# A change to a kernel

A Trainium2 kernel in raw Bass. Each change is traced through the code before it is run; then its result is given, and at the end why.

## The inputs

From the reference program:

~~~python
D_MODEL = 1024
BATCH = 1
SEQ = 256
DEPTH = 2
CHUNK = 64
CONV_CH = 512
CONV_WIDTH = 3
GLA_HEADS = 4
GLA_DK = 64
GLA_DV = 128
GLA_KW = GLA_HEADS * GLA_DK
GLA_VW = GLA_HEADS * GLA_DV
GATE_RANK = 16
GATE_NORMALIZER = 16.0
GATE_LOG_MIN = -1.0
MIX_WIDTH = CONV_CH + GLA_VW
IN_WIDTH = 3 * CONV_CH + 2 * GLA_KW + 2 * GLA_VW + GATE_RANK
IN_SPLITS = (
    CONV_CH,
    2 * CONV_CH,
    3 * CONV_CH,
    3 * CONV_CH + GLA_KW,
    3 * CONV_CH + 2 * GLA_KW,
    3 * CONV_CH + 2 * GLA_KW + GLA_VW,
    3 * CONV_CH + 2 * GLA_KW + 2 * GLA_VW,
)
D_FF = 2816
N_EXPERTS = 8
TOP_K = 2
D_FF_EXPERT = 2816
N_DENSE = (DEPTH + 1) // 2
N_MOE = DEPTH // 2
DEEPNORM_ALPHA = (2.0 * DEPTH) ** 0.25
DEEPNORM_BETA = (8.0 * DEPTH) ** -0.25
LN_EPS = 1e-5
RMS_EPS = 1e-6
N_A = DEPTH // 2
N_B = DEPTH - N_A
PLE_DIM = 256
FOX_HEADS = 16
FOX_HEAD_DIM = D_MODEL // FOX_HEADS
FOX_IN = 3 * D_MODEL + FOX_HEADS
FOX_GATE_BIAS = 3.0
MLA_HEADS = 16
QK_NOPE_DIM = 128
BLOCK_Q = 128
def setup_inputs(seed=0):
    out = dict(first_inputs(seed))
    for name, value in second_inputs(seed + 1).items():
        if name != "x":
            out[name + "_2"] = value
    return out
def setup_inputs(seed=0):
    import zlib
    import numpy as np
    out = dict(_drawn_inputs(seed))
    spreads = {}
    factors = {'gk_b': 8.0,
     'gla_norm_w': 5.828,
     'ple_b_gate_2': 8.0,
     'fox_b_f_2': 44.576,
     'mla_q_norm_2': 8.0,
     'kv_norm_2': 8.0}
    for name, (base, spread) in spreads.items():
        noise = np.random.default_rng([zlib.crc32(name.encode()), seed]).standard_normal(out[name].shape)
        drawn = base * np.exp(spread * noise) if base else spread * noise
        out[name] = __import__('jax').numpy.asarray(drawn.astype(out[name].dtype))
    for name, factor in factors.items():
        out[name] = (out[name] * factor).astype(out[name].dtype)
    return out
~~~

## The kernel

This version passes the check below. Parts that the changes do not touch are left out, as marked.

~~~python
from contextlib import ExitStack
from functools import partial
import numpy as np
import concourse.bass as bass
from concourse import mybir
F32 = mybir.dt.float32
F32R = mybir.dt.float32r
U32 = mybir.dt.uint32
ALU = mybir.AluOpType
ACT = mybir.ActivationFunctionType
AX = mybir.AxisListType
P = 128
S = 256
T = S // P
D = 1024
# ... lines 16 to 35 left out
EXPERTS = 8
# ... lines 37 to 56 left out
RING = 6
# ... lines 58 to 121 left out
    half = ROPE // 2
# ... lines 123 to 159 left out
        new.free, new.src = self.free + e.get("free", 0), self.src + e.get("src", 0)
# ... lines 161 to 163 left out
def stages():
    plan = [("start", 0), ("ada", 0)]
# ... lines 166 to 183 left out
def build(nc, I, out):
    plan = stages()
    tallies = [Tally()]
    for kind, _ in plan:
        tallies.append(tallies[-1].after(kind))
    steps = [(kind, arg, t, plan[max(i - 1, 0)][0]) for i, ((kind, arg), t) in enumerate(zip(plan, tallies))]
    def woven(i):
        kinds = [plan[j][0] if j < len(plan) else None for j in range(i, i + 4)]
        if kinds[0] == "ln" and kinds[1] == "trs8":
            return i + 1
        if kinds[0] == "ln" and kinds[1:3] == ["mod", "trs8"]:
# ... lines 195 to 200 stand in the diff
    def split_in_tail(i):
        return plan[i][0] == "ffn" and plan[i + 2][0] == "trs8" and plan[i + 3][0] in ("fox", "ple")
    def split_early(i):
        kind, _, n, _ = steps[i + 1]
        if kind in ("gla", "fox", "out1", "out2", "ple", "ffn"):
            return kind, n
        return None, None
    with ExitStack() as ctx:
        def sb(name, cols, dt=F32, rows=P):
            return ctx.enter_context(nc.sbuf_tensor(name, [rows, cols], dt))
        def sem(name):
            return ctx.enter_context(nc.semaphore(name))
        G = ctx.enter_context(nc.psum_tensor("G", [P, 2, 512], F32))
        TB = ctx.enter_context(nc.psum_tensor("TB", [P, 2, 512], F32))
        A = ctx.enter_context(nc.psum_tensor("A", [P, 4, 512], F32))
# ... lines 216 to 225 left out
        small = sb("small", 296)
# ... lines 227 to 230 left out
        crowded = sb("crowded", 1, U32)
# ... lines 232 to 237 left out
        def split_tensor(name, cols, at):
# ... lines 239 to 241 left out
        pick = split_tensor("pick", 2 * S, pack_at)
# ... lines 243 to 252 left out
        l_hi = [sb(f"l_hi{j}", 1024, F32R) for j in range(2)]
        l_lo = [sb(f"l_lo{j}", 1024, F32R) for j in range(2)]
# ... lines 255 to 264 left out
        def C(name):
            a, b = CONST_COLS[name]
            return con[:, a:b]
# ... lines 268 to 279 left out
        src = area(4096, T, D)
# ... lines 281 to 341 left out
        condT = small[:, 60:68]
        one = small[0:1, 68:69]
        c_row = hbuf[0:1, :]
        nmax = small[:, 76:78]
        rsum = small[:, 80:112].rearrange("p (t h) -> p t h", t=T)
        rinv = small[:, 112:144].rearrange("p (t h) -> p t h", t=T)
        logit = small[:, 144:160].rearrange("p (t e) -> p t e", t=T)
# ... lines 349 to 354 stand in the diff
        idxf = small[:, 184:200].rearrange("p (t e) -> p t e", t=T)
        route = small[:, 200:216].rearrange("p (t e) -> p t e", t=T)
        rtmp = small[:, 216:232].rearrange("p (t e) -> p t e", t=T)
        slotid = rtmp
        slot_w = small[:, 248:250]
        member = small[:, 232:248].rearrange("p (t e) -> p t e", t=T)
        amax = small[:, 256:272].rearrange("p (i h) -> p i h", i=PROBS)
# ... lines 362 to 366 left out
        acc_free = sem("acc_free")
        down_used = sem("down_used")
        act_ready = sem("act_ready")
        dve_ready = sem("dve_ready")
        pool_ready = sem("pool_ready")
        src_ready = sem("src_ready")
        dve_step = sem("dve_step")
# ... lines 374 to 443 left out
        moe_lo = sem("moe_hidden_lo_ready")
        moe_packed = sem("moe_packed_out_ready")
# ... lines 446 to 451 stand in the diff
        moe_back = sem("moe_put_back_ready")
        moe_picked = sem("moe_pick_ready")
        moe_gathered = sem("moe_gathered")
        moe_u_hi = sem("moe_u_hi_ready")
        moe_u_lo = sem("moe_u_lo_ready")
        moe_cleared = sem("moe_sum_cleared")
        moe_src_hi = sem("moe_src_hi_ready")
        moe_src_lo = sem("moe_src_lo_ready")
# ... lines 460 to 492 left out
        def raw_loads(at):
# ... lines 494 to 496 left out
            j = same.index(at)
            loads = [16 * (2 if PIECES[b][0] == "both" else 1) for b in same[j % ring::ring]]
            return sum(loads[:j // ring + 1]), sum(loads)
        def linear_bank(c, b):
            return (TB if c % 2 else G)[:, b, :]
        def gla_bank(c, b):
# ... lines 503 to 508 stand in the diff
            return divmod(i, groups)
        def bank_filled(vcols):
# ... lines 511 to 524 left out
        def _(sp):
# ... lines 526 to 693 left out
        def _(pe):
# ... lines 695 to 705 left out
            def mm(o, lhsT, rhs, start, stop):
                return nc.tensor.matmul(o, lhsT, rhs, start=start, stop=stop, skip_group_check=True)
            def tok(t):
                return slice(t * P, (t + 1) * P)
# ... lines 710 to 766 left out
            def keep_clock(count, bank, cols=512):
                for _ in range(count):
                    mm(bank[:, 0:cols], ident, con[:, 0:cols], True, True)
# ... lines 770 to 848 left out
            def run(n, units, walk, past, first_of, last_of, fresh_acc):
# ... lines 850 to 896 left out
                def step(j, c):
# ... lines 898 to 905 left out
            def run_dense(n, second_half, latent):
# ... lines 907 to 952 left out
                def down_product(j, c):
                    if j == 0:
                        pe.wait_ge(acc_free, n.free)
# ... lines 956 to 997 left out
                def step(j, c):
# ... lines 999 to 1007 left out
            def run_packed(n):
# ... lines 1009 to 1042 left out
                def turn_picks(p):
                    for e in range(2):
                        for t in range(T):
                            last = nc.tensor.transpose(TB[:, 1, tok(2 * e + t)],
                                                       pick[:, t * S + e * P:t * S + e * P + P].bitcast(F32), ident)
                    last.then_inc(moe_back_turned, 1)
# ... lines 1049 to 1058 stand in the diff
                    pe.wait_ge(moe_packed, 2 * p + e + 1)
                    pe.wait_ge(moe_packed_lo, 2 * p + e + 1)
                    if t and bank == 2 * e:
                        pe.wait_ge(moe_added, 2 * (2 * p + e) + 1)
                    for half in range(2):
                        cols = slice(half * 512, half * 512 + 512)
                        back = put_back[:, e * S + t * P:e * S + t * P + P]
                        mm(A[:, bank + half, :], back, packed_hi[:, cols], True, False)
                        last = mm(A[:, bank + half, :], back, packed_lo[:, cols], False, True)
                    last.then_inc(moe_scattered, 1)
                def gather(p, j):
                    if j == 0:
                        pe.wait_ge(moe_picked, p + 1)
# ... lines 1072 to 1092 stand in the diff
                        up_piece(p, "gate", e, u, q, 0)
                def ups(p, e, u):
                    unit = p * 2 * UNITS + e * UNITS + u
                    if unit:
# ... lines 1097 to 1112 stand in the diff
                            if u in (1, 2) and (p or e):
                                scatter(*((p, 0) if e else (p - 1, 1)), u - 1, 0 if e else 2)
                            if e == 0 and u == 3:
# ... lines 1116 to 1214 left out
            for index, (kind, arg, n, before) in enumerate(steps):
# ... lines 1216 to 1287 left out
                elif kind == "gla":
# ... lines 1289 to 1310 left out
                    def running_sums(t):
                        if t:
                            pe.wait_ge(gla_dec_ready, arg + 1)
                        bank = A[:, 1 - t, :]
# ... lines 1315 to 1343 left out
                    def heads_out(t):
                        pe.wait_ge(gla_state, 2 * arg + t + 1)
                        bank = A[:, 1 - t, :]
# ... lines 1347 to 1358 left out
                    def conv_sum(t):
# ... lines 1360 to 1366 left out
                        mm(o, C("shift2"), proj[:, t, C_H:C_H + CONV], False, True).then_inc(gla_conv, 1)
# ... lines 1368 to 1398 left out
                    if n.free:
                        pe.wait_ge(acc_free, n.free)
                    low_product()
                    linear(n, 6, uhv, ulv, 2, open_banks(n), gla_bank, g_done, True, between=between)
                elif kind in ("out1", "out2"):
                    pe.wait_ge(t_evac, n.tg)
                    pe.wait_ge(acc_free, n.free)
# ... lines 1406 to 1419 left out
                elif kind == "moe":
                    pe.wait_ge(t_evac, n.tg)
                    pe.wait_ge(dve_ready, n.dve)
# ... lines 1423 to 1426 left out
                    with pe.Else():
                        pe.wait_ge(acc_free, n.free)
                        pe.drain().then_inc(moe_used, RING)
                        with pe.Fori(0, PAIRS) as i:
                            run_all(n, i)
                elif kind == "router":
# ... lines 1433 to 1435 left out
                    for k in range(KD):
                        cols = slice(k * EXPERTS, (k + 1) * EXPERTS)
                        last = mm3(G[0:EXPERTS, n.g % 2, 0:S], rout_hi[:, cols], rout_lo[:, cols], uhv[:, k, :], ulv[:, k, :],
                                   k == 0, k == KD - 1)
                    last.then_inc(g_done, 1)
                    pe.wait_ge(g_read, n.g + 1)
                    for t in range(T):
# ... lines 1443 to 1448 stand in the diff
                        open_g(g)
                        last = mm(G[:, g % 2, 0:EXPERTS], C("tri"), member[:, t, :], True, t == 0)
                        if t:
                            mm(G[:, g % 2, 0:EXPERTS], ones, member[:, 0, :], False, True)
# ... lines 1453 to 1458 stand in the diff
                    wv = slot(n.w, KD, KVLORA + ROPE)
                    pe.wait_ge(acc_free, n.free)
# ... lines 1461 to 1464 left out
                elif kind == "kvturn":
                    pe.wait_ge(dve_ready, steps[KV_AT][2].dve + 3)
                    transposes(n.tg, [ckv[:, t, tok(k)] for k in range(2) for t in range(T)])
                    transposes(n.tg + 1, [krd[:, t, :] for t in range(T)])
                elif kind == "fox":
                    pe.wait_ge(t_evac, n.tg)
                    def gate_products(c, q):
                        if (c, q) == (1, 3):
                            pe.wait_ge(gate_lo_ready, 1)
                            pe.wait_ge(s_attn, 64)
                            pe.wait_ge(acc_free, n.free)
# ... lines 1476 to 1483 left out
                        if (c, q) == (3, 3):
                            pe.wait_ge(dve_ready, n.dve + 2)
# ... lines 1486 to 1499 left out
                elif kind == "mla":
# ... lines 1501 to 1503 left out
                    pe.wait_ge(acc_free, n.free)
# ... lines 1505 to 1522 left out
                    pe.wait_ge(dve_ready, n.dve + 3)
# ... lines 1524 to 1532 left out
                elif kind == "ple":
# ... lines 1534 to 1538 left out
                    pe.wait_ge(acc_free, n.free)
# ... lines 1540 to 1548 left out
        def _(act):
            act.dma_start(c_row, I["c"]).then_inc(s_c, 16)
            act.dma_start(x, I["x"][0].rearrange("(t p) c -> p t c", p=P)).then_inc(s_x, 16)
            step = [0]
            def link(ins):
                step[0] += 1
                ins.then_inc(act_step, 1)
                act.wait_ge(act_step, step[0])
            def evac(tg, dst, cols=4 * P, rows=P, func=ACT.Copy, scale=1.0):
                act.wait_ge(t_done, tg + 1)
                nc.scalar.activation(flat(dst), TB[0:rows, tg % 2, 0:cols], func, scale=scale).then_inc(t_evac, 1)
            def log_gate(g, dst, cols):
# ... lines 1561 to 1563 left out
                nc.scalar.activation(dst, dst, ACT.Ln, bias=1.0).then_inc(act_ready, 1)
            def sum_squares(g, t, h, cols, junk, signal):
                ins = nc.scalar.activation(junk, G[:, g % 2, h * cols:(h + 1) * cols], ACT.Square,
                                           accum_out=ssq[:, t, h:h + 1])
                if signal:
                    ins.then_inc(act_ready, 1)
            def attention(tg0, max0):
                for i in range(GROUPS + 2):
                    if i >= 2:
                        evac(tg0 + i - 2, pbT[:, i % 2])
                    if i < GROUPS:
# ... lines 1575 to 1581 left out
                        last.then_inc(act_ready, 1)
# ... lines 1583 to 1598 left out
            def gather_rows(group, bank):
# ... lines 1600 to 1602 left out
                nc.scalar.activation(ada_rows[:, :], bank, ACT.Copy).then_inc(ada_rows_ready, 1)
            def rounder(n, past, third_free, by_tile=False):
                def piece(j, c, q):
# ... lines 1606 to 1628 left out
                    nc.scalar.activation(to[:, :], raw, ACT.Copy).then_inc(hi_ready, 1)
                return piece
            def run_packed(n):
                def round_piece(p, at):
                    raw, full, _, _ = raw_piece(n, at)
                    loaded, per_pair = raw_loads(at)
                    act.wait_ge(full, p * per_pair + loaded)
                    nc.scalar.activation(w_hi[at % RING][:, :], raw, ACT.Copy).then_inc(hi_ready, 1)
                def silu(p, e, u, bank, cols):
# ... lines 1638 to 1640 left out
                    nc.scalar.activation(sg[:, 0:cols], G[:, bank, 0:cols], ACT.Silu).then_inc(moe_silu, 1)
                def turned(p, e, u):
# ... lines 1643 to 1645 left out
                    nc.scalar.activation(hth[:, 0:cols], TB[:, unit % 2, 0:cols], ACT.Copy).then_inc(moe_hi, 1)
                def back(p):
# ... lines 1648 to 1650 left out
                    nc.scalar.activation(put_back[:, :], TB[:, 1, :], ACT.Copy) \
                        .then_inc(moe_back, 1)
                def outputs(p, e):
                    if p or e:
                        act.wait_ge(moe_scattered, 2 * (2 * p + e))
                    nc.scalar.activation(packed_hi[:, :], A[:, 2 * e:2 * e + 2, :].rearrange("p h c -> p (h c)"), ACT.Copy) \
                        .then_inc(moe_packed, 1)
# ... lines 1658 to 1664 stand in the diff
                    act.wait_ge(moe_used, p * PAIR + at + 1)
                    if kind == "gate" and q == 3:
                        silu(p, e, u, 0, WCOLS)
# ... lines 1668 to 1697 left out
            def run_all(n, i):
                def round_piece(at):
                    raw, full, _, _ = raw_piece(n, at)
# ... lines 1701 to 1703 left out
                    nc.scalar.activation(w_hi[at % RING][:, :], raw, ACT.Copy).then_inc(hi_ready, 1)
                def behind(at):
# ... lines 1706 to 1708 left out
                    act.wait_ge(moe_used, i * PAIR + (at + 1 + RING))
# ... lines 1710 to 1730 left out
            def run_dense(n, tail):
                piece = dense_rounder(n)
                def silu(c, t):
                    act.wait_ge(g_done, c * 2 + (n.g + t + 1))
                    nc.scalar.activation(sgt[:, t, :], G[:, t, 0:FU], ACT.Silu).then_inc(act_ready, 1)
                def turned(j, c):
                    act.wait_ge(t_done, c + (n.tg + 1))
                    nc.scalar.activation(hth[:, :], TB[:, (n.tg + j) % 2, :], ACT.Copy).then_inc(act_ready, 1)
                def turned_tile(t):
# ... lines 1740 to 1742 left out
                    nc.scalar.activation(hth[:, :].rearrange("p (f s) -> p f s", f=2)[at],
                                         TB[:, tg % 2, :].rearrange("p (f s) -> p f s", f=2)[at], ACT.Copy) \
                        .then_inc(act_ready, 1)
                def step(j, c):
# ... lines 1747 to 1773 left out
            def read_bank(g, dst, cols):
                act.wait_ge(g_done, g + 1)
                nc.scalar.activation(flat(dst), G[:, g % 2, 0:cols], ACT.Copy).then_inc(g_read, 1)
# ... lines 1777 to 1784 left out
            for index, (kind, arg, n, before) in enumerate(steps):
# ... lines 1786 to 1830 left out
                elif kind == "gla":
# ... lines 1832 to 1837 left out
                    def exponentials(t):
                        act.wait_ge(gla_cum, T * arg + t + 1)
                        bank = A[:, 1 - t, :]
# ... lines 1841 to 1945 left out
        def _(pool):
# ... lines 1947 to 1977 left out
            def link(ins):
                steps_done[0] += 1
                ins.then_inc(pool_step, 1)
                pool.wait_ge(pool_step, steps_done[0])
# ... lines 1982 to 2001 left out
            for index, (kind, arg, n, _) in enumerate(steps):
# ... lines 2003 to 2006 left out
                elif kind == "ln":
# ... lines 2008 to 2011 left out
                    pool.wait_ge(src_ready, n.src + (4 if folded else 2))
# ... lines 2013 to 2031 left out
        def _(dve):
            V = nc.vector
            step = [0]
            def link(ins):
                step[0] += 1
                ins.then_inc(dve_step, 1)
                dve.wait_ge(dve_step, step[0])
# ... lines 2039 to 2044 left out
            def log_sigmoid(g, scratch, cols, a):
                dve.wait_ge(act_ready, a)
                V.scalar_tensor_tensor(out=scratch, in0=G[:, g % 2, 0:cols], scalar=0.0, in1=scratch,
                                       op0=ALU.min, op1=ALU.subtract).then_inc(g_read, 1)
                dve.wait_ge(g_read, g + 1)
            def mean_eps(t, width, size, a):
                dve.wait_ge(act_ready, a)
                V.tensor_scalar(ve[:, t, 0:width], ssq[:, t, 0:width], 1.0 / size, RMS_EPS,
                                ALU.mult, ALU.add).then_inc(dve_ready, 1)
# ... lines 2054 to 2061 left out
            def attention(n, g0, tg0, max0, fox):
                banks = bank_filled(FOX_D if fox else VH)
                mask = con[:, CONST_COLS["open"][0]:CONST_COLS["causal"][1]]
                for i in range(GROUPS + 4):
                    if i < GROUPS:
# ... lines 2067 to 2072 left out
                        bank = G[:, (g0 + i) % 2].rearrange("p (h s) -> p h s", h=len(heads))
                        shut = (mask if t else C("causal")).unsqueeze(1).to_broadcast([P, len(heads), cols])
                        if fox:
                            V.tensor_tensor(part, bank, shut, ALU.add).then_inc(g_read, 1)
                        else:
                            V.scalar_tensor_tensor(out=part, in0=bank, scalar=float((NOPE + ROPE) ** -0.5), in1=shut,
                                                   op0=ALU.mult, op1=ALU.add).then_inc(g_read, 1)
# ... lines 2080 to 2085 left out
                dve.wait_ge(acc_free, n.free + len(banks))
            def weighted(n, at, t, b, fox):
# ... lines 2088 to 2091 left out
                V.tensor_tensor((src if fox else src2)[:, t, b * 512:(b + 1) * 512].rearrange("p (h d) -> p h d", h=size),
                                A[:, 2 * t + b if fox else b, :].rearrange("p (h d) -> p h d", h=size),
                                rinv[:, t, heads].unsqueeze(2).to_broadcast([P, size, width]), ALU.mult) \
                    .then_inc(acc_free, 1)
            def linear_rest(n, c, q, slots=range(6)):
                at = q % 2
                dve.wait_ge(hi_ready, n.lo + 4 * c + q + 1)
                V.tensor_tensor(l_lo[at][:, :], wide[(n.w + slots[c]) % RW][:, q * 1024:(q + 1) * 1024],
                                l_hi[at][:, :].bitcast(F32), ALU.subtract).then_inc(lo_ready, 1)
            def add_rows(l, group, banks, js=range(4)):
                for j in js:
# ... lines 2103 to 2106 left out
                    V.tensor_tensor(dst, banks[j % len(banks)], dst, ALU.add).then_inc(ada_read, 1)
# ... lines 2108 to 2118 left out
            def resters(n, units, past, by_tile=False):
                def piece(j, c, q):
# ... lines 2121 to 2126 left out
                        count = down_pieces(c, q - 4, units)
                        if by_tile and j == units - 1:
                            to = q - 4
# ... lines 2130 to 2135 stand in the diff
                    V.scalar_tensor_tensor(out=xt, in0=xt, scalar=mv[:, t, 0:1], in1=lnp[:, 0:D],
                                           op0=ALU.subtract, op1=ALU.mult).then_inc(x_centred, 1)
                else:
                    dve.wait_ge(x_centred, T * layer + t + 1)
                    V.scalar_tensor_tensor(out=xt, in0=xt, scalar=rstd[:, t, 0:1], in1=lnp[:, D:2 * D],
                                           op0=ALU.mult, op1=ALU.add).then_inc(x_ready, 1)
            def run_packed(n):
                def rest(p, at):
                    dve.wait_ge(hi_ready, n.lo + p * PAIR + at + 1)
                    V.tensor_tensor(w_lo[at % RING][:, :], raw_piece(n, at)[0], w_hi[at % RING][:, :].bitcast(F32),
                                    ALU.subtract).then_inc(lo_ready, 1)
# ... lines 2147 to 2151 left out
                def turned(p, e, u):
# ... lines 2153 to 2155 left out
                    V.tensor_tensor(htl[:, 0:cols], TB[:, unit % 2, 0:cols], hth[:, 0:cols].bitcast(F32),
                                    ALU.subtract).then_inc(moe_lo, 1)
                def add(p, e, t, bank):
# ... lines 2159 to 2163 left out
                    else:
                        V.tensor_tensor(moe_sum[:, t, :], moe_sum[:, t, :], acc, ALU.add).then_inc(moe_added, 1)
                def picks(p):
                    for e in range(2):
                        col = 2 * p + e
                        for t in range(T):
                            last = V.tensor_scalar(pick[:, t * S + e * P:t * S + e * P + P], C("slots"),
                                                   slotid[:, t, col:col + 1], None, ALU.is_equal)
                    last.then_inc(moe_picked, 1)
                def slot_weights(p):
# ... lines 2174 to 2180 stand in the diff
                    V.tensor_tensor(packed_lo[:, :], A[:, 2 * e:2 * e + 2, :].rearrange("p h c -> p (h c)"),
                                    packed_hi[:, :].bitcast(F32), ALU.subtract).then_inc(moe_packed_lo, 1)
# ... lines 2183 to 2189 stand in the diff
                    if kind == "gate" and q == 3 and unit_before(e, u):
                        turned(p, *unit_before(e, u))
                    if kind == "up" and q == 1 and u in (1, 2) and (p or e):
                        add(*((p, 0) if e else (p - 1, 1)), u - 1, 0 if e else 2)
# ... lines 2194 to 2201 left out
                    if kind == "both" and q == 3:
                        product(p, e, u, G[:, 1, FU:2 * FU], FU)
                        if e and p < PAIRS - 1:
                            gathered(p + 1, 0)
                            slot_weights(p + 1)
                    if kind == "down" and e == 1 and u == UNITS - 2:
                        if q == 1:
                            turned(p, 1, UNITS - 1)
                        if q < 3 and p < PAIRS - 1:
                            gathered(p + 1, q + 1)
# ... lines 2212 to 2230 stand in the diff
                    add(PAIRS - 1, 1, t, 2 - 2 * t)
                dve.wait_ge(moe_added, 4 * PAIRS)
            def run_all(n, i):
                def rest(at):
                    dve.wait_ge(hi_ready, i * PAIR + (n.lo + at + 1))
                    V.tensor_tensor(w_lo[at % RING][:, :], raw_piece(n, at)[0], w_hi[at % RING][:, :].bitcast(F32),
                                    ALU.subtract).then_inc(lo_ready, 1)
# ... lines 2238 to 2250 left out
                def behind(at):
# ... lines 2252 to 2254 left out
                    dve.wait_ge(moe_used, i * PAIR + (at + 1 + RING))
# ... lines 2256 to 2274 left out
            def run_dense(n, tail, after_first, dense):
                piece = resters(n, NU, 0, True)
                def product(c, t):
                    dve.wait_ge(act_ready, c * 3 + (n.act + t + 1))
                    V.tensor_tensor(hid[:, 0, t, :], sgt[:, t, :], G[:, t, FU:2 * FU], ALU.mult).then_inc(g_read, 1)
                def turned(j, c):
                    dve.wait_ge(act_ready, c * 3 + (n.act + 3))
                    V.tensor_tensor(htl[:, :], TB[:, (n.tg + j) % 2, :], hth[:, :].bitcast(F32), ALU.subtract) \
                        .then_inc(t_evac, 1)
                def turned_tile(t):
                    tg = n.tg + NU - 1 + t
                    dve.wait_ge(act_ready, n.act + 3 * NU + t)
                    at = (slice(None), slice(None), slice(t * P, (t + 1) * P))
                    V.tensor_tensor(htl[:, :].rearrange("p (f s) -> p f s", f=2)[at],
                                    TB[:, tg % 2, :].rearrange("p (f s) -> p f s", f=2)[at],
                                    hth[:, :].rearrange("p (f s) -> p f s", f=2)[at].bitcast(F32),
                                    ALU.subtract).then_inc(t_evac, 1)
                def step(j, c):
# ... lines 2293 to 2333 left out
            def lower_half(kind, n, i, groups, before=None):
# ... lines 2335 to 2338 left out
                dve.wait_ge(act_ready, n.act + i + 1)
                V.tensor_tensor(lo[at], TB[:, (n.tg + i) % 2, :].rearrange("p (k s) -> p k s", k=4),
                                hi[at].bitcast(F32), ALU.subtract).then_inc(t_evac, 1)
            def modulate(t, row):
                link(V.scalar_tensor_tensor(out=src[:, t, :], in0=mod[:, row + 1, :], scalar=1.0, in1=x[:, t, :],
                                            op0=ALU.add, op1=ALU.mult))
                V.tensor_tensor(src[:, t, :], src[:, t, :], mod[:, row, :], ALU.add).then_inc(src_ready, 1)
            def folded(n, t, row):
# ... lines 2347 to 2350 left out
                V.scalar_tensor_tensor(out=src[:, t, :], in0=src[:, t, :], scalar=rstd[:, t, 0:1], in1=mod[:, row, :],
                                       op0=ALU.mult, op1=ALU.add).then_inc(src_ready, 2)
# ... lines 2353 to 2381 left out
                V.tensor_scalar(ve[:, t, 0:1], mv[:, t, 1:2], (4.0 if arg[0] == "half" else 1.0) * LN_EPS, None,
                                ALU.add).then_inc(dve_ready, 1)
# ... lines 2384 to 2390 left out
            def woven_norm(index, arg, n, before):
# ... lines 2392 to 2403 left out
                step = 1 if row is None else 2
# ... lines 2405 to 2448 left out
            for index, (kind, arg, n, before) in enumerate(steps):
# ... lines 2450 to 2463 left out
                elif kind == "gla":
# ... lines 2465 to 2479 left out
                    def masked(f):
                        dve.wait_ge(gla_scores, 2 * arg + f + 1)
                        V.tensor_tensor(stm[:, f], A[:, f, :].rearrange("p (h i) -> p h i", h=HEADS),
                                        C("cum").unsqueeze(1).to_broadcast([P, HEADS, P]), ALU.mult).then_inc(gla_masked, 1)
# ... lines 2484 to 2498 left out
                    def mean_square(t):
                        dve.wait_ge(gla_squares, T * arg + t + 1)
                        V.tensor_scalar(ve[:, t, 0:HEADS], ssq[:, t, 0:HEADS], 1.0 / DV, RMS_EPS,
                                        ALU.mult, ALU.add).then_inc(dve_ready, 1)
# ... lines 2503 to 2588 left out
                elif kind == "ln":
                    for t in range(T):
# ... lines 2591 to 2593 left out
                        if t:
                            V.tensor_copy(nmax[0:1, 0:1], mv[0:1, 0, 0:1]).then_inc(acc_free, 1)
# ... lines 2596 to 2598 left out
                    dve.wait_ge(src_ready, n.src + 2)
                elif kind == "ffn":
                    run_dense(n, partial(early_rest, index + 2) if split_in_tail(index) else None, partial(latent, steps[KV_AT][2]) if index == KV_AT + 2 else None,
                              arg == "dense")
# ... lines 2603 to 2611 stand in the diff
                            late_norm(1, part // 2, part % 2)
                        with dve.Fori(0, PAIRS) as i:
                            run_all(n, i)
                elif kind in ("out1", "out2"):
# ... lines 2616 to 2621 left out
                    for p in range(2, 4 * chunks):
# ... lines 2623 to 2625 left out
                        V.tensor_tensor(lo[:, :], wide[(n.w + c) % RW][:, q * 1024:(q + 1) * 1024], hi[:, :].bitcast(F32),
                                        ALU.subtract).then_inc(lo_ready, 1)
                        if arg[0] == "w_out":
                            between(c, q)
                elif kind in ("trs8", "trs16"):
                    groups = 4 if kind == "trs16" else 2
                    if index not in tied:
                        for i in range(T * groups):
                            if i == (0 if before == "kvdown" else groups):
                                early_rest(index, 0)
                                if before == "kvdown":
                                    early_rest(index, 1)
                            lower_half(kind, n, i, groups, before)
# ... lines 2639 to 2648 stand in the diff
                    V.tensor_copy(small[:, 144:160], G[:, (n.g + 1) % 2, 0:T * EXPERTS]).then_inc(g_read, 1)
                    dve.wait_ge(g_read, n.g + 2)
                    V.max(top8[:, 0, :], logit[:, 0, :])
                    link(V.max(top8[:, 1, :], logit[:, 1, :]))
                    V.tensor_tensor(gap, top8[:, :, 1], top8[:, :, 0], ALU.subtract).then_inc(dve_ready, 1)
                    V.max_index(idx8[:, 0:8], top8[:, 0, :], logit[:, 0, :])
                    link(V.max_index(idx8[:, 8:16], top8[:, 1, :], logit[:, 1, :]))
                    link(V.tensor_copy(small[:, 184:200], idx8[:, :]))
                    for t in range(T):
                        last = V.tensor_scalar(rtmp[:, t, :], C("experts"), idxf[:, t, 1:2], None, ALU.is_equal)
                    link(last)
                    for t in range(T):
                        last = V.scalar_tensor_tensor(out=member[:, t, :], in0=C("experts"), scalar=idxf[:, t, 0:1],
# ... lines 2662 to 2688 stand in the diff
                            at = 4 * c + 2 * b
                            return V.tensor_scalar(flat(fqT[:, at:at + 2, :]), linear_bank(c, b), FOX_D ** -0.5, None,
                                                   ALU.mult)
# ... lines 2692 to 2699 left out
                    def gate_terms(c, q):
                        if (c, q) == (3, 1):
                            dve.wait_ge(act_ready, n.act + 1)
                            for t in range(T):
                                V.scalar_tensor_tensor(out=fls[:, t, :], in0=A[:, t, 0:FOX_H], scalar=0.0, in1=flt[:, t, :],
                                                       op0=ALU.min, op1=ALU.subtract).then_inc(dve_ready, 1)
                    V.memset(ncT, 0.0).then_inc(gate_cleared, 1)
                    dve.wait_ge(gate_hi_ready, 1)
                    V.tensor_tensor(fgate_lo[:, :], fgate_raw, fgate_hi[:, :].bitcast(F32), ALU.subtract).then_inc(gate_lo_ready, 1)
# ... lines 2709 to 2712 left out
                elif kind == "mla":
# ... lines 2714 to 2734 left out
                    V.tensor_copy(nmax[0:1, 0:1], rstd[0:1, 0, 0:1]).then_inc(dve_ready, 1)
# ... lines 2736 to 2762 left out
~~~

## The check

Each version is built for the chip and then run in the instruction-level simulator with its race detector on. The run must end, and the outputs must be finite and agree with the reference within bounds. A version can fail by a data race, a semaphore race, a deadlock, NaN or inf, wrong values, a read of memory that it has not written, or a refusal by the build. The simulator fills memory that was never written with NaN and refuses most reads of bytes that still belong to an earlier tile.

## Change 1, to the kernel above

~~~diff
--- before.py
+++ after.py
@@ -195,6 +195,7 @@
             return i + 2
         return None
     KV_AT = [kind for kind, _ in plan].index("kvdown")
+    MOE_AT = [kind for kind, _ in plan].index("moe")
     tied = {woven(i): i for i in range(len(plan)) if woven(i)}
     def late_half(i):
         return i in tied and plan[i + 1][0] in ("ffn", "ple")
@@ -349,6 +350,7 @@
         logit_T = hbuf[0:EXPERTS, 0:S]
         top8 = small[:, 160:176].rearrange("p (t e) -> p t e", t=T)
         gap = small[:, 176:178]
+        fullest = small[:, 272:273]
         e2 = small[:, 178:180]
         w1 = small[:, 180:182]
         w2 = small[:, 182:184]
@@ -446,6 +448,7 @@
         moe_scattered = sem("moe_scattered")
         moe_added = sem("moe_added")
         moe_packed_lo = sem("moe_packed_out_lo_ready")
+        moe_routed = sem("moe_routing_weights_ready")
         moe_slot_sum = sem("moe_slot_weights_summed")
         moe_slot_w = sem("moe_slot_weights_ready")
         moe_back_turned = sem("moe_put_back_turned")
@@ -503,6 +506,8 @@
             return (G if c % 2 else TB)[:, b, :]
         def ada_loads(l, i):
             return 10 * l + i // RD + 1
+        def gather_bank(j):
+            return 2 * (j % 2)
         def turn_order(i, groups, before):
             if before == "gla":
                 return i % T, groups - 1 - i // T
@@ -1049,10 +1054,13 @@
                 def slot_weights(p):
                     if p:
                         pe.wait_ge(moe_silu, p * 2 * UNITS - 1)
+                    else:
+                        pe.wait_ge(moe_routed, 1)
+                    bank = G[:, 0, :] if p else TB[:, 1, :]
                     for e in range(2):
                         for t in range(T):
                             col = 2 * p + e
-                            last = mm(G[:, 0, e:e + 1], pick[:, t * S + e * P:t * S + e * P + P].bitcast(F32),
+                            last = mm(bank[:, e:e + 1], pick[:, t * S + e * P:t * S + e * P + P].bitcast(F32),
                                       route[:, t, col:col + 1], t == 0, t == 1)
                     last.then_inc(moe_slot_sum, 1)
                 def scatter(p, e, t, bank):
@@ -1072,21 +1080,25 @@
                         if p:
                             pe.wait_ge(moe_added, 2 * (2 * p - 1))
                     for half, evacuated, at in ((l_hi, moe_u_hi, 0), (l_lo, moe_u_lo, 1)):
-                        if p or j:
-                            pe.wait_ge(evacuated, 4 * p + j)
+                        if p or j >= 2:
+                            pe.wait_ge(evacuated, 4 * p + (j if p else j - 1))
+                        if p == 0 and j == 0 and at:
+                            pe.wait_ge(moe_src_lo, T)
+                        bank = at if p else gather_bank(j) + at
                         for cc in range(2):
                             for t in range(T):
-                                last = mm(A[:, at, cc * S:(cc + 1) * S], half[t][:, tok(2 * j + cc)],
+                                last = mm(A[:, bank, cc * S:(cc + 1) * S], half[t][:, tok(2 * j + cc)],
                                           pick[:, t * S:(t + 1) * S], t == 0, t == 1)
                         last.then_inc(moe_gathered, 1)
-                    if j == 0:
+                    if j == 0 and p:
                         slot_weights(p)
                 def gates(p, e, u):
                     unit = p * 2 * UNITS + e * UNITS + u
                     if e == 0 and u == 0:
                         pe.wait_ge(moe_u_hi, 4 * (p + 1))
                         pe.wait_ge(moe_u_lo, 4 * (p + 1))
-                        pe.wait_ge(moe_slot_w, p + 1)
+                        if p:
+                            pe.wait_ge(moe_slot_w, p + 1)
                     if unit:
                         pe.wait_ge(moe_silu, unit)
                     for q in range(4):
@@ -1097,16 +1109,15 @@
                         pe.wait_ge(moe_product, unit)
                     for q in range(4):
                         up_piece(p, "up", e, u, q, 1)
-                pe.wait_ge(acc_free, n.free)
-                keep_clock(6, A[:, 3, :])
                 pe.wait_ge(moe_src_hi, T)
-                pe.wait_ge(moe_src_lo, T)
                 for j in range(4):
                     gather(0, j)
                 for p in range(PAIRS):
                     for e in range(2):
                         for u in range(UNITS - 1):
                             gates(p, e, u)
+                            if (p, e, u) == (0, 0, 0):
+                                slot_weights(0)
                             before = unit_before(e, u)
                             if before:
                                 turn(p, *before)
@@ -1443,6 +1454,8 @@
                         last = nc.tensor.transpose(G[:, (n.g + 1) % 2, t * EXPERTS:(t + 1) * EXPERTS], logit_T[:, tok(t)],
                                                    ident[0:EXPERTS, 0:EXPERTS])
                     last.then_inc(g_done, 1)
+                    pe.wait_ge(acc_free, n.free)
+                    keep_clock(2, A[:, 3, :])
                     pe.wait_ge(dve_ready, n.dve + 2)
                     for t in range(T):
                         g = n.g + 2 + t
@@ -1453,6 +1466,7 @@
                             mm(G[:, g % 2, EXPERTS:2 * EXPERTS], ones, member[:, 0, :], True, False)
                             last = mm(G[:, g % 2, EXPERTS:2 * EXPERTS], ones, member[:, 1, :], False, True)
                         last.then_inc(g_done, 1)
+                    keep_clock(2, A[:, 3, :])
                 elif kind == "kvdown":
                     pe.wait_ge(t_evac, n.tg)
                     wide_ready(n.w)
@@ -1658,7 +1672,8 @@
                 def gathered(p, j):
                     act.wait_ge(moe_gathered, 8 * p + 2 * j + 1)
                     nc.scalar.activation(uh[:, :].rearrange("p (e k s) -> p k e s", e=2, k=KD)[:, 2 * j:2 * j + 2],
-                                         A[:, 0, :].rearrange("p (k e s) -> p k e s", k=2, e=2), ACT.Copy) \
+                                         A[:, 0 if p else gather_bank(j), :].rearrange("p (k e s) -> p k e s", k=2, e=2),
+                                         ACT.Copy) \
                         .then_inc(moe_u_hi, 1)
                 def behind(p, at):
                     kind, e, u, q = PIECES[at]
@@ -2130,6 +2145,24 @@
                     dve.wait_ge(hi_ready, past * 6 + count + n.lo)
                     V.tensor_tensor(w_lo[to][:, :], raw, w_hi[to][:, :].bitcast(F32), ALU.subtract).then_inc(lo_ready, 1)
                 return piece
+            def source_low(t):
+                dve.wait_ge(moe_src_hi, t + 1)
+                V.tensor_tensor(l_lo[t][:, :], src[:, t, :], l_hi[t][:, :].bitcast(F32), ALU.subtract) \
+                    .then_inc(moe_src_lo, 1)
+            def route_weights(n):
+                scratch = rsum[:, :, 0:EXPERTS]
+                dve.wait_ge(act_ready, n.act + 1)
+                link(V.tensor_scalar(w1, e2, 1.0, None, ALU.add))
+                link(V.reciprocal(w1, w1))
+                link(V.tensor_tensor(w2, e2, w1, ALU.mult))
+                for t in range(T):
+                    V.tensor_scalar(scratch[:, t, :], C("experts"), idxf[:, t, 0:1], w1[:, t:t + 1], ALU.is_equal, ALU.mult)
+                    link(V.tensor_scalar(route[:, t, :], C("experts"), idxf[:, t, 1:2], w2[:, t:t + 1],
+                                         ALU.is_equal, ALU.mult))
+                for t in range(T):
+                    last = V.tensor_tensor(route[:, t, :], route[:, t, :], scratch[:, t, :], ALU.add)
+                last.then_inc(moe_routed, 1)
+                dve.wait_ge(moe_routed, 1)
             def late_norm(layer, t, half):
                 xt = x[:, t, :]
                 if half == 0:
@@ -2174,7 +2207,7 @@
                     dve.wait_ge(moe_slot_sum, p + 1)
                     if p:
                         dve.wait_ge(moe_product, p * 2 * UNITS)
-                    V.tensor_copy(slot_w, G[:, 0, 0:2]).then_inc(moe_slot_w, 1)
+                    V.tensor_copy(slot_w, G[:, 0, 0:2] if p else TB[:, 1, 0:2]).then_inc(moe_slot_w, 1)
                     dve.wait_ge(moe_slot_w, p + 1)
                 def output_low(p, e):
                     dve.wait_ge(moe_packed, 2 * p + e + 1)
@@ -2183,7 +2216,8 @@
                 def gathered(p, j):
                     dve.wait_ge(moe_gathered, 8 * p + 2 * j + 2)
                     V.tensor_copy(ul[:, :].rearrange("p (e k s) -> p k e s", e=2, k=KD)[:, 2 * j:2 * j + 2],
-                                  A[:, 1, :].rearrange("p (k e s) -> p k e s", k=2, e=2)).then_inc(moe_u_lo, 1)
+                                  A[:, 1 if p else gather_bank(j) + 1, :].rearrange("p (k e s) -> p k e s", k=2, e=2)) \
+                        .then_inc(moe_u_lo, 1)
                 def behind(p, at):
                     kind, e, u, q = PIECES[at]
                     dve.wait_ge(moe_used, p * PAIR + at + 1)
@@ -2212,19 +2246,25 @@
                     if kind == "down" and u == UNITS - 1 and q == 1:
                         output_low(p, e)
                 picks(0)
-                for q in range(2):
-                    rest(0, q)
-                for j in range(4):
-                    gathered(0, j)
-                    if j == 0:
-                        slot_weights(0)
+                source_low(1)
+                rest(0, 0)
+                gathered(0, 0)
+                gathered(0, 1)
+                rest(0, 1)
+                gathered(0, 2)
+                gathered(0, 3)
+                for at in (2, 3):
+                    rest(0, at)
+                route_weights(steps[MOE_AT - 1][2])
                 for p in range(PAIRS):
                     for at in range(PAIR):
-                        if p == 0 and at < 2:
+                        if p == 0 and at < 4:
                             continue
                         if p or at >= RING:
                             behind(p - 1 if at < RING else p, (at - RING) % PAIR)
                         rest(p, at)
+                        if p == 0 and at == RING - 1:
+                            slot_weights(0)
                 for at in range(PAIR - RING, PAIR):
                     behind(PAIRS - 1, at)
                 for t in range(T):
@@ -2603,9 +2643,12 @@
                 elif kind == "moe":
                     dve.wait_ge(dve_ready, n.dve)
                     full = dve.value_load(crowded[0:1, 0:1], min_val=0, max_val=1)
+                    linked = step[0]
                     with dve.If(full == 0):
                         run_packed(n)
+                    step[0] = linked
                     with dve.Else():
+                        route_weights(steps[index - 1][2])
                         V.memset(moe_sum, 0.0).then_inc(moe_cleared, 1)
                         dve.wait_ge(moe_cleared, 1)
                         for part in range(4):
@@ -2639,10 +2682,6 @@
                         if before != "kvdown":
                             early_rest(index, 1)
                 elif kind == "router":
-                    def source_low(t):
-                        dve.wait_ge(moe_src_hi, t + 1)
-                        V.tensor_tensor(l_lo[t][:, :], src[:, t, :], l_hi[t][:, :].bitcast(F32), ALU.subtract) \
-                            .then_inc(moe_src_lo, 1)
                     dve.wait_ge(g_done, n.g + 1)
                     V.tensor_copy(logit_T, G[0:EXPERTS, n.g % 2, 0:S]).then_inc(g_read, 1)
                     dve.wait_ge(g_done, n.g + 2)
@@ -2662,27 +2701,16 @@
                                                       in1=rtmp[:, t, :], op0=ALU.is_equal, op1=ALU.add)
                     last.then_inc(dve_ready, 1)
                     source_low(0)
-                    dve.wait_ge(act_ready, n.act + 1)
-                    link(V.tensor_scalar(w1, e2, 1.0, None, ALU.add))
-                    link(V.reciprocal(w1, w1))
-                    link(V.tensor_tensor(w2, e2, w1, ALU.mult))
-                    source_low(1)
                     dve.wait_ge(dve_ready, n.dve + 2)
-                    for t in range(T):
-                        link(V.tensor_scalar(rtmp[:, t, :], C("experts"), idxf[:, t, 0:1], w1[:, t:t + 1],
-                                             ALU.is_equal, ALU.mult))
-                        link(V.tensor_scalar(route[:, t, :], C("experts"), idxf[:, t, 1:2], w2[:, t:t + 1],
-                                             ALU.is_equal, ALU.mult))
-                        link(V.tensor_tensor(route[:, t, :], route[:, t, :], rtmp[:, t, :], ALU.add))
                     for t in range(T):
                         g = n.g + 2 + t
                         dve.wait_ge(g_done, g + 1)
                         link(V.tensor_tensor(slotid[:, t, :], G[:, g % 2, 0:EXPERTS], member[:, t, :], ALU.mult))
                         if t:
-                            link(V.tensor_reduce(gap[:, 0:1], G[:, g % 2, EXPERTS:2 * EXPERTS], AX.X, ALU.max))
+                            link(V.tensor_reduce(fullest, G[:, g % 2, EXPERTS:2 * EXPERTS], AX.X, ALU.max))
                         link(V.tensor_scalar(slotid[:, t, :], slotid[:, t, :], -1.0, None, ALU.add))
                         V.tensor_copy(nmax[0:1, 0:1], G[0:1, g % 2, 0:1]).then_inc(g_read, 1)
-                    V.tensor_scalar(crowded[:, :], gap[:, 0:1], float(P), None, ALU.is_gt).then_inc(dve_ready, 1)
+                    V.tensor_scalar(crowded[:, :], fullest, float(P), None, ALU.is_gt).then_inc(dve_ready, 1)
                 elif kind == "fox":
                     def read_out(c, b):
                         if c < 2:
~~~

### Trace

1. Hunks in order.
   - `MOE_AT` is added: plan index of "moe".
   - `fullest = small[:, 272:273]`, one column.
   - Semaphore `moe_routed`.
   - `gather_bank(j)`: 0, 2, 0, 2.
   - PE `slot_weights`: pair 0 uses `TB[:, 1, :]` and waits `moe_routed`.
   - PE `gather`: pair 0 alternates A banks 0/1 and 2/3; evacuation waits relaxed; the `moe_src_lo` wait moves inside.
   - PE `gates`: the `moe_slot_w` wait is kept only for p > 0.
   - PE packed start: the `acc_free` wait and `keep_clock(6)` go; `slot_weights(0)` follows the first gates.
   - PE router: `acc_free` wait and two `keep_clock(2)` on A bank 3.
   - ACT `gathered`: new banks.
   - DVE: `source_low` and `route_weights` become helpers; `slot_weights` and `gathered` use new banks; the packed start is reordered.
   - DVE moe: `step[0]` saved and restored; `route_weights` also in Else.
   - DVE router: weights removed, reduce goes to `fullest`.

2. `fullest`. `small` has 296 columns and `amax` ends at 272, so the slice is in bounds. Lines 362 to 366 are left out and could name column 272, which cannot be settled. It lives only from the linked `tensor_reduce` to the `crowded` op that reads it. Writer precedes reader through `link`.

3. Does dropping `dve.wait_ge(act_ready, n.act + 1)` from the router expose `gap`? ACT makes `e2` from `gap`, and the old reduce overwrote `gap[:, 0:1]`. The reduce now writes `fullest`, so there is no such overwrite left. `e2` itself is read only in `route_weights`, after that same wait.

4. `route_weights` operands. `rtmp` and `slotid` are one memory, and `slotid` is now live when the weights are formed. The scratch is `rsum[:, :, 0:EXPERTS]`, columns 80 to 87 and 96 to 103, so `slotid` at 216 to 231 survives for `picks(1)` onward. The chain w1, reciprocal, w2 is linked. Per t, the scratch write carries no increment, but the following route write does; the FIFO engine finishes them in order, so `link` covers both. The final adds end in `moe_routed`, waited by DVE itself and by PE. Two-op `tensor_scalar` with fp32 [P,1] scalars on SBUF is a legal form.

5. Link counting. One call links 3 + 2 = 5 times. In the packed branch step goes from L to L+5; `step[0] = linked` returns it to L, and Else reaches L+5 too. Only one branch executes, so code after it sees semaphore and Python count both L+5. Printed parts of either branch hold no other `link`. The name `step` inside `woven_norm` and `run_dense` is local there, so it does not rebind the list.

6. Gather banks, pair 0, by hand.
   - j=0: `moe_picked` ≥ 1; hi goes to bank 0, then `moe_src_lo` ≥ 2, lo to bank 1. `moe_gathered` 1, 2.
   - j=1: no evacuation wait; banks 2 and 3, count 3, 4.
   - j=2: `moe_u_hi` ≥ 1, bank 0, count 5; `moe_u_lo` ≥ 1, bank 1, count 6. Exactly the evacuation of j=0 is needed.
   - j=3: ≥ 2 on each, banks 2, 3, count 7, 8.
   
   ACT reads `gather_bank(j)` after 2j+1, DVE reads the bank above after 2j+2. No two engines share a bank at any time. For p=1, j=0 the wait is 4, meaning all pair-0 copies are out; banks 0/1 as before.
   The down products into A follow `gates(0,0,0)`, which waits 4 and 4. Closed.

7. Is A still protected at its first write? The wait `acc_free >= n.free` now sits in the router. The router's printed DVE code increments no `acc_free`, so the router's count equals moe's, and all those increments precede the router's DVE work. PE issues in order, so gathers and both `keep_clock` calls follow it. Bank 3 gets only PE writes until gather j=1 restarts it with `start`. The Else branch keeps its own wait.

8. Could the new DVE order deadlock? DVE: picks(0), source_low(1), rest(0,0), gathered 0, 1, rest(0,1), gathered 2, 3, rest(0,2), rest(0,3), route_weights, rest(0,4), rest(0,5), slot_weights(0).
   `source_low(1)` needs `moe_src_hi` ≥ 2 from ACT, which PE also demands. Gathers 0 and 1 need nothing further from DVE. Gather 2 lo needs `moe_u_lo` ≥ 1, which needs rest(0,0) and hence ACT's first rounding. ACT's interleaving is left out, but the earlier protocol made gather 1's lo half wait for DVE `gathered(0,0)`, itself after rest(0,0) and rest(0,1). ACT's `gathered(0,2)`, needing count 5, therefore already had to come after both roundings. Under the new order ACT can hold at most gathered 0 and 1 ahead of a rounding, and both are satisfiable. No cycle.

9. `slot_weights(0)`. PE runs `gates(0,0,0)` on pieces 0 to 3; their lows come from rest(0,0..3), before `route_weights`. PE then waits `moe_routed` ≥ 1, issued by DVE without needing PE's up pieces. DVE next does rest 4 and 5, whose ring slots need no `behind`, then waits `moe_slot_sum` ≥ 1. PE delivers it directly after `moe_routed`. Progress holds.

10. TB bank 1 lifetime. The moe entry waits `t_evac >= n.tg`, so earlier readers are gone. The two columns are closed groups in sequence, each start after the previous stop, so bit clearing over the bank, as the Trainium skill's PSUM page describes, loses no open sum. Unit 0's transpose uses `TB[:, 0]`. Unit 1's uses bank 1, but it needs unit 1's hidden values, whose DVE products follow the `slot_w` copy and its wait. `turn_picks` comes at u=3, later still. DVE reading bank 1 while PE writes bank 0 is no collision.

11. Is `slot_w` ready for its user? Products begin in DVE's `behind`, first called at at=6, after at=5 ran `slot_weights(0)` and waited `moe_slot_w` ≥ 1. The removed PE wait guarded G bank 0, which pair 0 no longer uses for the sums. Pairs 1 to 3 keep it.

12. `source_low(1)` later: it reads `src` tile 1 and `l_hi[1]` after `picks(0)` writes `pick`. Whether `pick` overlays `src` depends on `pack_at`, left out. Printed writers of other buffers in the window give no conflict. PE reads `l_lo[1]` only after `moe_src_lo` ≥ 2. In Else no printed reader needs `l_lo`.

13. Forecast: the riskiest new access is the pair-0 sum in TB bank 1, closed by `t_evac` in front and the DVE product order behind. The alternating gather banks are closed by the j − 1 waits. No printed line yields a fault; residual doubt is left-out placement of column 272 and `pick`. The version is expected to pass.

Verdict before the run: it passes the check (chance of passing: 85 in 100).

### Result

The version passed the check. It also gave the right result on a Trainium2 chip.

## Why change 1 passed

A near version failed with a data race:

~~~text
RaceCondition: Single-core race (core 0)
WRITE(small) without proper synchronization with prior op READ(small) which is Activation instruction #245, but this WRITE is only synchronized with Activation instructions through #243.
Prior Instruction I-15413 : ACT Activation wait:S[dve_ready]>=11 out=[dt.float32@small_set+178:[[296, 128], [1, 2]]] in=[dt.float32@small_set+176:[[296, 128], [1, 2]], 0, 1, 0] func=ActivationFunctionType.Exp  update:S[act_ready]++1
Current Instruction I-20393 : DVE TensorReduce wait:S[dve_step]>=51 out=[dt.float32@small_set+176:[[296, 128], [1, 1]]] in=[dt.float32@G_set+520:[[1024, 128], [1, 8]]] op=AluOpType.max axis=AxisListType.X  update:S[dve_step]++1
~~~

From that version to this one:

~~~diff
--- before.py
+++ after.py
@@ -351,4 +351,5 @@
         top8 = small[:, 160:176].rearrange("p (t e) -> p t e", t=T)
         gap = small[:, 176:178]
+        fullest = small[:, 272:273]
         e2 = small[:, 178:180]
         w1 = small[:, 180:182]
@@ -2707,8 +2708,8 @@
                         link(V.tensor_tensor(slotid[:, t, :], G[:, g % 2, 0:EXPERTS], member[:, t, :], ALU.mult))
                         if t:
-                            link(V.tensor_reduce(gap[:, 0:1], G[:, g % 2, EXPERTS:2 * EXPERTS], AX.X, ALU.max))
+                            link(V.tensor_reduce(fullest, G[:, g % 2, EXPERTS:2 * EXPERTS], AX.X, ALU.max))
                         link(V.tensor_scalar(slotid[:, t, :], slotid[:, t, :], -1.0, None, ALU.add))
                         V.tensor_copy(nmax[0:1, 0:1], G[0:1, g % 2, 0:1]).then_inc(g_read, 1)
-                    V.tensor_scalar(crowded[:, :], gap[:, 0:1], float(P), None, ALU.is_gt).then_inc(dve_ready, 1)
+                    V.tensor_scalar(crowded[:, :], fullest, float(P), None, ALU.is_gt).then_inc(dve_ready, 1)
                 elif kind == "fox":
                     def read_out(c, b):
~~~

The easiest break is the reuse of `gap` in the router. ACT reads `gap` (columns 176 and 177 of `small`) to write `e2` at 178. In the kernel before the change, `V.tensor_reduce(gap[:, 0:1], ...)` overwrote column 176, but the Vector queue had already passed `dve.wait_ge(act_ready, n.act + 1)`, the signal of that ACT read.

The change moves this wait into `route_weights`, which runs only after the router. The reduce in the router then has no wait on that ACT read. The passing version sends the reduce to `fullest = small[:, 272:273]`, and `crowded` reads `fullest`, so nothing writes `gap` while ACT may still read it. `e2` is still read only after the moved wait.

The near version kept the reduce on `gap[:, 0:1]`. Its message names exactly this pair: the ACT `Exp` I-15413 with `in` at `small_set+176` and `out` at `small_set+178`, and the DVE `TensorReduce` I-20393 with `out` at `small_set+176`. The write waits on `dve_step` only and is ordered after Activation instructions through #243, while the read is #245.

The deciding rule comes from the message: a write must be ordered after the other engine's earlier read of the same bytes.

The trace in hindsight. The forecast was right. Step 3 decided it: it named the dropped `act_ready` wait, the overwrite of `gap[:, 0:1]`, and `fullest` as what removes it, which the near version's message confirms.

The five links of `route_weights`, the gather counts 1 to 8 and the waits of 1 and 2 for j = 2 and 3 recount correctly.

Steps 2, 7, 8, 10 and 12 rested partly on left-out lines: the use of column 272, the `Tally` counts behind `n.free`, ACT's order, the place of `turn_picks`, and where `pick` lies. The pass settles these doubts for the checked run. The Else branch may not have been taken; which branch ran is not shown.

To carry over. When a cross-engine wait is moved later to take work off a path, look at every instruction it used to precede, including writes that reuse the other engine's input as scratch, and check that each has another wait or other bytes (in PSUM, another bank or quadrant).
